# Earlier start for the gate-embedding products after the paired output projection, and a reshuffled DVE/ACT schedule for the attention-output operand sums

A Trainium2 kernel in raw Bass, reviewed for correctness before it was run.

## The reference

~~~python
import jax, jax.numpy as jnp
from jax import lax
import numpy as np
D_MODEL = 2048
BATCH = 1
SEQ = 256
DEPTH = 2
CHUNK = 64
Q_BLOCK = 128
N_A = DEPTH // 2
N_B = DEPTH - N_A
PLE_DIM = 256
RMS_EPS = 1e-6
NEG_INF = -1e30
SB_HEAD_DIM = 128
SB_HEADS = D_MODEL // SB_HEAD_DIM
SB_WIDTH = SB_HEADS * SB_HEAD_DIM
QK_NOPE_DIM = 128
QK_ROPE_DIM = 64
V_HEAD_DIM = 128
MLA_HEADS = D_MODEL // V_HEAD_DIM
Q_LORA_RANK = D_MODEL // 4
KV_LORA_RANK = D_MODEL // 4
MLA_WIDTH = MLA_HEADS * V_HEAD_DIM
QK_HEAD_DIM = QK_NOPE_DIM + QK_ROPE_DIM
ROPE_THETA = 10000.0
def rms_norm(x, g):
    xf = x.astype(jnp.float32)
    y = xf * lax.rsqrt(jnp.mean(xf * xf, axis=-1, keepdims=True) + RMS_EPS)
    return (y * g.astype(jnp.float32)).astype(x.dtype)
def rope_tables(seq_len):
    inv = 1.0 / (ROPE_THETA ** (jnp.arange(0, QK_ROPE_DIM, 2, dtype=jnp.float32) / QK_ROPE_DIM))
    ang = jnp.arange(seq_len, dtype=jnp.float32)[:, None] * inv[None, :]
    return jnp.cos(ang), jnp.sin(ang)
def apply_rope(t, cos, sin):
    tf = t.astype(jnp.float32)
    t1, t2 = jnp.split(tf, 2, axis=-1)
    return jnp.concatenate([t1 * cos - t2 * sin, t1 * sin + t2 * cos], axis=-1).astype(t.dtype)
def to_blocks(t):
    b, s = t.shape[:2]
    t = t.reshape((b, s // Q_BLOCK, Q_BLOCK) + t.shape[2:])
    return jnp.moveaxis(t, 1, 0)
def from_blocks(t):
    t = jnp.moveaxis(t, 0, 1)
    return t.reshape((t.shape[0], t.shape[1] * t.shape[2]) + t.shape[3:])
def stick_breaking_attention(q, k, v):
    s_len, dh = q.shape[1], q.shape[-1]
    scale = dh ** -0.5
    kpos = jnp.arange(s_len)
    def one_block(args):
        i, qi = args
        qpos = i * Q_BLOCK + jnp.arange(Q_BLOCK)
        z = jnp.einsum('bqhd,bkhd->bhqk', qi, k, preferred_element_type=jnp.float32) * scale
        strict = kpos[None, :] < qpos[:, None]
        log_keep = jnp.where(strict, jax.nn.log_sigmoid(-z), 0.0)
        later = lax.cumsum(log_keep, axis=3, reverse=True) - log_keep
        w = jnp.where(strict, jnp.exp(jax.nn.log_sigmoid(z) + later), 0.0)
        return jnp.einsum('bhqk,bkhd->bqhd', w.astype(v.dtype), v)
    out = lax.map(one_block, (jnp.arange(s_len // Q_BLOCK), to_blocks(q)))
    return from_blocks(out)
def mla_attention(q_nope, q_rope, k_nope, k_rope, v):
    s_len = q_nope.shape[1]
    scale = QK_HEAD_DIM ** -0.5
    kchunk = jnp.arange(s_len) // CHUNK
    def one_block(args):
        i, qn, qr = args
        qchunk = (i * Q_BLOCK + jnp.arange(Q_BLOCK)) // CHUNK
        s = (jnp.einsum('bqhd,bkhd->bhqk', qn, k_nope, preferred_element_type=jnp.float32)
             + jnp.einsum('bqhr,bkr->bhqk', qr, k_rope, preferred_element_type=jnp.float32)) * scale
        s = jnp.where(kchunk[None, :] <= qchunk[:, None], s, NEG_INF)
        prob = jax.nn.softmax(s, axis=-1)
        return jnp.einsum('bhqk,bkhd->bqhd', prob.astype(v.dtype), v)
    out = lax.map(one_block, (jnp.arange(s_len // Q_BLOCK), to_blocks(q_nope), to_blocks(q_rope)))
    return from_blocks(out)
def mixer_a(h, w_in, w_out):
    b, s, _ = h.shape
    q, k, v, g = jnp.split(h @ w_in, 4, axis=-1)
    heads = lambda t: t.reshape(b, s, SB_HEADS, SB_HEAD_DIM)
    o = stick_breaking_attention(heads(q), heads(k), heads(v)).reshape(b, s, SB_WIDTH)
    return (o * jax.nn.silu(g)) @ w_out
def shared_kv(x, kv_norm, w_dkv, kv_latent_norm, w_uk, w_uv, cos, sin):
    b, s, _ = x.shape
    ckv, k_rope = jnp.split(rms_norm(x, kv_norm) @ w_dkv, [KV_LORA_RANK], axis=-1)
    ckv = rms_norm(ckv, kv_latent_norm)
    k_nope = (ckv @ w_uk).reshape(b, s, MLA_HEADS, QK_NOPE_DIM)
    v = (ckv @ w_uv).reshape(b, s, MLA_HEADS, V_HEAD_DIM)
    k_rope = apply_rope(k_rope, cos, sin)
    return k_nope, k_rope, v
def mixer_b(h, kv, w_in, q_latent_norm, w_uq, w_out, cos, sin):
    b, s, _ = h.shape
    k_nope, k_rope, v = kv
    cq, g = jnp.split(h @ w_in, [Q_LORA_RANK], axis=-1)
    q = (rms_norm(cq, q_latent_norm) @ w_uq).reshape(b, s, MLA_HEADS, QK_HEAD_DIM)
    q_nope, q_rope = jnp.split(q, [QK_NOPE_DIM], axis=-1)
    q_rope = apply_rope(q_rope, cos[:, None, :], sin[:, None, :])
    o = mla_attention(q_nope, q_rope, k_nope, k_rope, v).reshape(b, s, MLA_WIDTH)
    return (o * jax.nn.silu(g)) @ w_out
def residual_update(x, out, g_post, p_i, w_pp, w_pg):
    x = x + rms_norm(out, g_post)
    return x + (p_i @ w_pp) * jax.nn.sigmoid(x @ w_pg)
def first_inputs(seed: int = 0) -> dict:
    key = jax.random.key(seed)
    ks = jax.random.split(key, 17)
    def w(k, shape, fan_in):
        return jax.random.normal(k, shape, jnp.float32) * fan_in ** -0.5
    def gain(k, shape):
        return 1.0 + 0.05 * jax.random.normal(k, shape, jnp.float32)
    return {
        "x": jax.random.normal(ks[0], (BATCH, SEQ, D_MODEL), jnp.float32),
        "p": jax.random.normal(ks[1], (DEPTH, BATCH, SEQ, PLE_DIM), jnp.float32),
        "norm_pre": gain(ks[2], (DEPTH, D_MODEL)),
        "norm_post": gain(ks[3], (DEPTH, D_MODEL)),
        "w_in_a": w(ks[4], (N_A, D_MODEL, 4 * SB_WIDTH), D_MODEL),
        "w_out_a": w(ks[5], (N_A, SB_WIDTH, D_MODEL), SB_WIDTH),
        "w_in_b": w(ks[6], (N_B, D_MODEL, Q_LORA_RANK + MLA_WIDTH), D_MODEL),
        "q_latent_norm": gain(ks[7], (N_B, Q_LORA_RANK)),
        "w_uq": w(ks[8], (N_B, Q_LORA_RANK, MLA_HEADS * QK_HEAD_DIM), Q_LORA_RANK),
        "w_out_b": w(ks[9], (N_B, MLA_WIDTH, D_MODEL), MLA_WIDTH),
        "kv_norm": gain(ks[10], (D_MODEL,)),
        "w_dkv": w(ks[11], (D_MODEL, KV_LORA_RANK + QK_ROPE_DIM), D_MODEL),
        "kv_latent_norm": gain(ks[12], (KV_LORA_RANK,)),
        "w_uk": w(ks[13], (KV_LORA_RANK, MLA_HEADS * QK_NOPE_DIM), KV_LORA_RANK),
        "w_uv": w(ks[14], (KV_LORA_RANK, MLA_WIDTH), KV_LORA_RANK),
        "w_ple_proj": w(ks[15], (DEPTH, PLE_DIM, D_MODEL), PLE_DIM),
        "w_ple_gate": w(ks[16], (DEPTH, D_MODEL, D_MODEL), D_MODEL),
    }
def first_block(x, p, norm_pre, norm_post, w_in_a, w_out_a, w_in_b, q_latent_norm, w_uq, w_out_b,
              kv_norm, w_dkv, kv_latent_norm, w_uk, w_uv, w_ple_proj, w_ple_gate):
    cos, sin = rope_tables(x.shape[1])
    for i in range(N_A):
        out = mixer_a(rms_norm(x, norm_pre[i]), w_in_a[i], w_out_a[i])
        x = residual_update(x, out, norm_post[i], p[i], w_ple_proj[i], w_ple_gate[i])
    kv = shared_kv(x, kv_norm, w_dkv, kv_latent_norm, w_uk, w_uv, cos, sin)
    for j in range(N_B):
        i = N_A + j
        out = mixer_b(rms_norm(x, norm_pre[i]), kv, w_in_b[j], q_latent_norm[j], w_uq[j], w_out_b[j], cos, sin)
        x = residual_update(x, out, norm_post[i], p[i], w_ple_proj[i], w_ple_gate[i])
    return x
DEPTH_2 = 1
N_META = 16
MIX_WIDTH = D_MODEL
GLA_WIDTH = MIX_WIDTH // 2
POOL_WIDTH = MIX_WIDTH - GLA_WIDTH
GLA_HEADS = 4
GLA_DV = GLA_WIDTH // GLA_HEADS
GLA_DK = GLA_DV // 2
GLA_KW = GLA_HEADS * GLA_DK
GATE_RANK = 16
GATE_TAU = 16.0
POOL_WINDOWS = (2, 4, 8, 16)
POOL_GROUPS = len(POOL_WINDOWS)
POOL_GC = POOL_WIDTH // POOL_GROUPS
D_FF = 4 * D_MODEL
EPS = 1e-6
SPLIT_POINTS = (
    GLA_KW,
    2 * GLA_KW,
    2 * GLA_KW + GLA_WIDTH,
    2 * GLA_KW + 2 * GLA_WIDTH,
    2 * GLA_KW + 2 * GLA_WIDTH + GATE_RANK,
)
D_IN = 2 * GLA_KW + 2 * GLA_WIDTH + GATE_RANK + POOL_WIDTH
def rmsnorm(x, w):
    xf = x.astype(jnp.float32)
    y = xf * lax.rsqrt(jnp.mean(xf * xf, axis=-1, keepdims=True) + EPS)
    return (y * w.astype(jnp.float32)).astype(x.dtype)
def gla_chunked(q, k, v, logg):
    B, T, H, DK = q.shape
    DV = v.shape[-1]
    N = T // CHUNK
    def chunks(a):
        return a.reshape(B, N, CHUNK, H, a.shape[-1]).transpose(0, 3, 1, 2, 4)
    q, k, v, logg = chunks(q), chunks(k), chunks(v), chunks(logg)
    G = jnp.cumsum(logg, axis=3)
    G_last = G[:, :, :, -1:, :]
    q_dec = q * jnp.exp(G)
    k_inv = k * jnp.exp(-G)
    causal = jnp.tril(jnp.ones((CHUNK, CHUNK), dtype=bool))
    scores = jnp.einsum('bhncd,bhnsd->bhncs', q_dec, k_inv)
    scores = jnp.where(causal, scores, 0.0)
    o_intra = jnp.einsum('bhncs,bhnsv->bhncv', scores, v)
    k_to_end = k * jnp.exp(G_last - G)
    dS = jnp.einsum('bhncd,bhncv->bhndv', k_to_end, v)
    decay = jnp.exp(G_last[:, :, :, 0, :])
    def step(S, inp):
        dec, ds = inp
        return dec[..., None] * S + ds, S
    S0 = jnp.zeros((B, H, DK, DV), jnp.float32)
    _, S_prev = lax.scan(step, S0, (decay.transpose(2, 0, 1, 3), dS.transpose(2, 0, 1, 3, 4)))
    S_prev = S_prev.transpose(1, 2, 0, 3, 4)
    o_inter = jnp.einsum('bhncd,bhndv->bhncv', q_dec, S_prev)
    o = o_intra + o_inter
    return o.transpose(0, 2, 3, 1, 4).reshape(B, T, H, DV)
def multiscale_pool(pu, pool_w, pool_scale):
    B, L, _ = pu.shape
    xg = pu.astype(jnp.float32).reshape(B, L, POOL_GROUPS, POOL_GC)
    cs = jnp.pad(jnp.cumsum(xg, axis=1), ((0, 0), (1, 0), (0, 0), (0, 0)))
    t = jnp.arange(L)
    win = jnp.array(POOL_WINDOWS, dtype=jnp.int32)
    lo = jnp.maximum(t[:, None] + 1 - win[None, :], 0)
    g_idx = jnp.arange(POOL_GROUPS)[None, :]
    window_sum = cs[:, 1:] - cs[:, lo, g_idx]
    count = (t[:, None] + 1 - lo).astype(jnp.float32)[None, :, :, None]
    y = window_sum / count - xg
    y = jnp.einsum('blgc,gcd->blgd', y, pool_w.astype(jnp.float32))
    return y.reshape(B, L, POOL_WIDTH) * pool_scale.astype(jnp.float32)
def hybrid_layer(h, norm1_w, w_in, gate_w2, gate_b, gla_norm_w, pool_w, pool_scale,
                 w_out, norm2_w, mlp_w1, mlp_w2):
    B, L, _ = h.shape
    u = rmsnorm(h, norm1_w)
    proj = u @ w_in
    q, k, v, r, glr, pu = jnp.split(proj, SPLIT_POINTS, axis=-1)
    g_raw = (glr @ gate_w2 + gate_b).astype(jnp.float32)
    logg = jax.nn.log_sigmoid(g_raw) / GATE_TAU
    pad = (-N_META) % CHUNK
    def heads(a, d):
        a = a.astype(jnp.float32).reshape(B, L, GLA_HEADS, d)
        return jnp.pad(a, ((0, 0), (pad, 0), (0, 0), (0, 0)))
    o = gla_chunked(heads(q, GLA_DK) * (GLA_DK ** -0.5), heads(k, GLA_DK),
                    heads(v, GLA_DV), heads(logg, GLA_DK))[:, pad:]
    o = rmsnorm(o, gla_norm_w)
    gate_out = jax.nn.silu(r.astype(jnp.float32)).reshape(B, L, GLA_HEADS, GLA_DV)
    o_gla = (o * gate_out).reshape(B, L, GLA_WIDTH)
    o_pool = multiscale_pool(pu, pool_w, pool_scale)
    mixed = jnp.concatenate([o_gla, o_pool], axis=-1).astype(h.dtype)
    h = h + mixed @ w_out
    z = rmsnorm(h, norm2_w) @ mlp_w1
    h = h + jnp.square(jax.nn.relu(z)) @ mlp_w2
    return h
def second_inputs(seed: int = 0) -> dict:
    key = jax.random.key(seed)
    ks = jax.random.split(key, 16)
    f32 = jnp.float32
    nrm = lambda k, shape, s: jax.random.normal(k, shape, f32) * s
    return {
        "x": nrm(ks[0], (BATCH, SEQ, D_MODEL), 1.0),
        "meta_tokens": nrm(ks[1], (N_META, D_MODEL), 1.0),
        "norm1_w": 1.0 + nrm(ks[2], (DEPTH_2, D_MODEL), 0.02),
        "w_in": nrm(ks[3], (DEPTH_2, D_MODEL, D_IN), D_MODEL ** -0.5),
        "gate_w2": nrm(ks[4], (DEPTH_2, GATE_RANK, GLA_KW), GATE_RANK ** -0.5),
        "gate_b": nrm(ks[5], (DEPTH_2, GLA_KW), 0.1),
        "gla_norm_w": 1.0 + nrm(ks[6], (DEPTH_2, GLA_DV), 0.02),
        "pool_w": nrm(ks[7], (DEPTH_2, POOL_GROUPS, POOL_GC, POOL_GC), POOL_GC ** -0.5),
        "pool_scale": 1.0 + nrm(ks[8], (DEPTH_2, POOL_WIDTH), 0.1),
        "w_out": nrm(ks[9], (DEPTH_2, MIX_WIDTH, D_MODEL), MIX_WIDTH ** -0.5),
        "norm2_w": 1.0 + nrm(ks[10], (DEPTH_2, D_MODEL), 0.02),
        "mlp_w1": nrm(ks[11], (DEPTH_2, D_MODEL, D_FF), D_MODEL ** -0.5),
        "mlp_w2": nrm(ks[12], (DEPTH_2, D_FF, D_MODEL), D_FF ** -0.5),
        "final_norm_w": 1.0 + nrm(ks[13], (D_MODEL,), 0.02),
    }
def second_block(x, meta_tokens, norm1_w, w_in, gate_w2, gate_b, gla_norm_w, pool_w,
              pool_scale, w_out, norm2_w, mlp_w1, mlp_w2, final_norm_w):
    B = x.shape[0]
    meta = jnp.broadcast_to(meta_tokens[None].astype(x.dtype), (B, N_META, D_MODEL))
    h = jnp.concatenate([meta, x], axis=1)
    for i in range(DEPTH_2):
        h = hybrid_layer(h, norm1_w[i], w_in[i], gate_w2[i], gate_b[i], gla_norm_w[i],
                         pool_w[i], pool_scale[i], w_out[i], norm2_w[i], mlp_w1[i], mlp_w2[i])
    h = rmsnorm(h, final_norm_w)
    return h[:, N_META:]
def setup_inputs(seed=0):
    out = dict(first_inputs(seed))
    for name, value in second_inputs(seed + 1).items():
        if name != "x":
            out[name + "_2"] = value
    return out
def reference(
    x, p, norm_pre, norm_post, w_in_a, w_out_a, w_in_b, q_latent_norm, w_uq, w_out_b, kv_norm,
    w_dkv, kv_latent_norm, w_uk, w_uv, w_ple_proj, w_ple_gate, meta_tokens_2, norm1_w_2, w_in_2,
    gate_w2_2, gate_b_2, gla_norm_w_2, pool_w_2, pool_scale_2, w_out_2, norm2_w_2, mlp_w1_2,
    mlp_w2_2, final_norm_w_2,
):
    x = first_block(
        x, p, norm_pre, norm_post, w_in_a, w_out_a, w_in_b, q_latent_norm, w_uq, w_out_b,
        kv_norm, w_dkv, kv_latent_norm, w_uk, w_uv, w_ple_proj, w_ple_gate,
    )
    return second_block(
        x, meta_tokens_2, norm1_w_2, w_in_2, gate_w2_2, gate_b_2, gla_norm_w_2, pool_w_2,
        pool_scale_2, w_out_2, norm2_w_2, mlp_w1_2, mlp_w2_2, final_norm_w_2,
    )
_drawn_inputs = setup_inputs
def setup_inputs(seed=0):
    import zlib
    import numpy as np
    out = dict(_drawn_inputs(seed))
    spreads = {}
    factors = {'norm1_w_2': 5.315,
     'gate_b_2': 6.104,
     'gla_norm_w_2': 8.0,
     'norm2_w_2': 14.298,
     'final_norm_w_2': 7.708,
     'pool_scale_2': 3.217}
    for name, (base, spread) in spreads.items():
        noise = np.random.default_rng([zlib.crc32(name.encode()), seed]).standard_normal(out[name].shape)
        drawn = base * np.exp(spread * noise) if base else spread * noise
        out[name] = __import__('jax').numpy.asarray(drawn.astype(out[name].dtype))
    for name, factor in factors.items():
        out[name] = (out[name] * factor).astype(out[name].dtype)
    return out
~~~

## The kernel before

This version passed the check below.

Parts that the change does not touch are left out, as marked.

~~~python
from contextlib import ExitStack
import numpy as np
import concourse.bass as bass
from concourse import mybir
F32 = mybir.dt.float32
F32R = mybir.dt.float32r
ALU = mybir.AluOpType
ACT = mybir.ActivationFunctionType
AX = mybir.AxisListType.X
P = 128
SEQ = 256
TT = SEQ // P
D = 2048
KT = D // P
CH = 512
NCH = D // CH
QT = CH // P
EPS = 1e-6
NEG = -1e30
HEADS = 16
HD = 128
ROPE = 64
LORA = 512
LK = LORA // P
QHEAD = HD + ROPE
CHUNK = 64
META = 16
GLA_H = 4
DK = 128
DV = 256
GKW = GLA_H * DK
GRANK = 16
TAU = 16.0
WINDOWS = (2, 4, 8, 16)
PGC = 256
DFF = 4 * D
LAST = {4: [6, 7]}
BLK = 32
FLIPPED = [("ogA", 3), ("x1", 3), ("ogB", 3), ("x3", 3), ("x5", 3)] + [(f"z{q}", c) for q in range(4) for c in range(4)]
MOVED = [(name, c) for name, cs in (("ogA", [2, 3]), ("x1", [3]), ("x2", [0, 1, 2]), ("ogB", [3]), ("x3", [3]), ("x4", [0, 1, 2]), ("x5", [0, 1, 2, 3])) for c in cs] + [(f"z{q}", c) for q in range(4) for c in range(4)]
X1_LATE = {1: [4, 5]}
OG_EARLY, OG_LATE = {6: [0, 1]}, {"ogA": {0: [2, 3]}, "ogB": {0: [2, 3], 2: [4, 5]}}
MIXED_EARLY = {7: [0, 1]}
UNIT = 1024
KVC = (LORA + ROPE) // 2
LEN = SEQ + META
LPAD = 2 * META + SEQ
RING = 4
FIRST = {1: [2, 3], 2: [4], 3: [5], 4: [6], 5: [7]}
PAIRED = DFF // D - 1
FAST = ((3, 5), (1, 3, 5))
SUMMED = sorted(set(FAST[0] + FAST[1]))
OUT_FAST = (1, 3, 5)
OUT_PAIRS = ("out_a2", "out_b2")
# ... lines 55 to 83 left out
SLOTS = HEADS // 2
# ... lines 85 to 87 left out
def constants():
# ... lines 89 to 94 left out
    parts = {
# ... lines 96 to 101 left out
        "cos_turned": np.tile(np.cos(ang).T, (4, 1)), "sin_turned": np.concatenate([-np.sin(ang).T, np.sin(ang).T] * 2, 0),
# ... lines 103 to 111 left out
def build(nc, w, const, out):
# ... lines 113 to 115 left out
    with ctx:
# ... lines 117 to 124 left out
        KB = 1024
# ... lines 126 to 249 left out
        acc = [[ctx.enter_context(nc.psum_tensor(f"acc{p}{t}", [P, CH], F32)) for t in range(TT)] for p in range(2)]
        tp = [ctx.enter_context(nc.psum_tensor(f"tp{p}", [P, CH], F32)) for p in range(2)]
        xb = [ctx.enter_context(nc.psum_tensor(f"xb{p}", [P, CH], F32)) for p in range(2)]
# ... lines 253 to 257 left out
        GC = {"pre0": 0, "pre1": 16, "kv": 32, "norm1": 48, "norm2": 64, "kvl": 80, "ql": 84, "gla": 88, "pool": 90}
        RS = {"pre0": 0, "post": 1, "pre1": 2, "kvl": 3, "ql": 4, "norm1": 5, "norm2": 0, "final": 1}
        sems = {}
        def sem(name):
            if name not in sems:
                sems[name] = ctx.enter_context(nc.semaphore(name))
# ... lines 264 to 270 left out
        NORMS = ("pre0", "post0", "pre1", "kvl", "ql", "post1", "norm1", "norm2")
# ... lines 272 to 293 left out
        OUT_SUMS = len(OUT_PAIRS) * len(OUT_FAST)
# ... lines 295 to 359 left out
        YAT = (0, 1, 0, 1)
        flat = mov[:, :].rearrange("p t i f b -> p (t i f b)").rearrange("p (f n) -> p f n", f=4)
        GLA_ROWS = [(kendT[:, :, :], kend[:, :, :]), (vT[:, 0:4, META:], vC[:, :, 0:2 * DV]), (vT[:, 4:8, META:], vC[:, :, 2 * DV:])]
# ... lines 363 to 473 left out
        def _(pe):
            b = [0]
            def product(s, j, hi, lo, r=0, rc=0, hooks={}, need=None, banks=None, behind=1, free=None):
                u, c = s.u0 + j * s.units, s.c0 + j
                bank = banks or acc[c % 2]
                if free:
                    free()
                elif c >= 2:
                    pe.wait_ge(evac_act, c - behind + rc)
# ... lines 483 to 548 left out
            X_DONE = {"x1": 0, "x2": 4, "x3": 8, "x4": 12}
# ... lines 550 to 562 left out
            pe.wait_ge(sem("x_first_in"), 16)
            for i, o in enumerate((tp[b[0] % 2], xb[1])):
                for t in range(TT):
                    mm = pe.transpose(o[:, t * P:(t + 1) * P], x[:, t, i * P:(i + 1) * P], ident)
# ... lines 567 to 593 left out
            for j in range(1, s.chunks):
                product(s, j, mhi, mlo)
            def turn_norms():
                pe.wait_ge(sem("gain_rows_in"), 8 * 16)
                batch([(gains[0:98, 0:P], 98, 0)])
            def qk_out():
                pe.wait_ge(evac_dve, S["v"].c0)
            product(S["v"], 0, mhi, mlo, hooks={6: [qk_out, turn_norms]})
            def logits(c):
                if c == 0:
# ... lines 604 to 649 left out
            for j in range(1, 4):
                product(S["v"], j, mhi, mlo, hooks=attention_of(j - 1))
            for j in range(4):
                hooks = attention_of(3 + j)
                if j == 3:
                    hooks = join(hooks, {6: [lambda: pe.wait_ge(sem("attA_o"), HEADS // 2)]}, turns("ogA", OG_EARLY))
                product(S["g"], j, mhi, mlo, hooks=hooks)
            def turn_meta():
                pe.wait_ge(sem("meta_in"), 16)
                batch([(metax[0:META, k * P:(k + 1) * P], META, k * META) for k in range(KT)])
            def pair_of_chunks(u0, n, kps, z, zs, summed, banks, bank_free, operand_ready, sums_ready):
                begun = set()
                def three(o, a, at, w_hi, w_lo, stop):
# ... lines 663 to 666 left out
                    return pe.matmul(o[:, :], a_lo[at], w_hi, start=False, stop=stop)
                def free(i, t):
                    if banks[i][t].name not in begun:
                        bank_free(i, t)
# ... lines 671 to 679 left out
                def both_tokens(uu, i, stop=False):
                    for t in range(TT):
                        free(i, t)
                        mm = three(banks[i][t], z, tokens(uu, t), *weights(uu, i), stop)
                    return mm
                def sums_products(uu):
# ... lines 686 to 692 left out
                    if n:
                        pe.wait_ge(sem("pair_sums"), 4 * n)
                    free(0, 1)
                    three(banks[0][1], z, tokens(kt, 1), t_hi[:, 3, :], t_lo[:, 3, :], False)
                    three(xb[0], zs, (slice(None), i, 0), t_hi[:, 0, :], t_lo[:, 0, :], last)
                    three(tp[1], zs, (slice(None), i, 1), t_hi[:, 2, :], t_lo[:, 2, :], last)
                    three(xb[1], zs, (slice(None), i, 2), t_hi[:, 1, :], t_lo[:, 1, :], last).then_inc(sem("quad_used"), 1)
                for kp in range(KT // 2):
                    one, two = 2 * kp, 2 * kp + 1
                    if kp in kps:
# ... lines 703 to 709 left out
                        unit_ready(two)
                        free(0, 0)
                        three(banks[0][0], z, tokens(two, 0), *weights(two, 0), False)
                        sums_ready(kp)
                        free(1, 0)
                        three(banks[1][0], zs, (slice(None), i, 3), *weights(two, 1), False).then_inc(unit_used, 1)
                        sums_products(two)
# ... lines 717 to 728 left out
                    else:
                        for uu in (one, two):
                            unit_ready(uu)
                            both_tokens(uu, 0)
                            both_tokens(uu, 1).then_inc(unit_used, 1)
                            sums_products(uu)
            def out_pair(layer):
                s = S[OUT_PAIRS[layer]]
                banks = [acc[(s.c0 + i) % 2] for i in range(2)]
                def bank_free(i, t):
                    pe.wait_ge(evac_act, s.c0 + i - 1)
                    pe.wait_ge(evac_dve, s.c0 + i - 1)
                def operand_ready(kp):
                    pass
                def sums_ready(kp):
                    pe.wait_ge(sem("zs_lo"), layer * len(OUT_FAST) + OUT_FAST.index(kp) + 1)
                    pe.wait_ge(evac_act, s.c0)
                pair_of_chunks(s.u0, layer, OUT_FAST, (bhi, blo), (og_hi, og_lo), OUT_FAST, banks, bank_free, operand_ready, sums_ready)
                pe.wait_ge(sem("pair_sums"), 4 * (layer + 1))
            def post(layer, y, x1, x2):
                ab = "ab"[layer]
                def gates_out():
                    pe.wait_ge(evac_act, gate_chunk_at(3) + 1)
                late = turns(y, OG_LATE[y])
                for hook in late.pop(0):
                    hook()
                for j in range(2):
                    product(S[f"out_{ab}"], j, bhi, blo, need=y if j == 0 else None, free=gates_out if layer and j == 0 else None, hooks=late if j == 0 else {})
                out_pair(layer)
                for j in range(4):
                    product(S[f"ple{layer}"], j, phi[:, layer], plo[:, layer])
                    if j % 2:
                        for f in (j - 1, j):
                            turn(x1, f)
                for j in range(4):
                    hooks = {} if j else turns(x1, X1_LATE)
                    if layer and j == 3:
                        hooks = join(hooks, {6: [turn_meta]})
                    product(S[f"gate{layer}"], j, *((ahi, alo) if layer else (bhi, blo)), need=x1 if j == 0 else None, hooks=hooks)
            post(0, "ogA", "x1", "x2")
            product(S["ckv"], 0, ahi, alo, need="x2", hooks=turns("x2", LAST))
            product(S["ckv"], 1, ahi, alo)
            c = S["ckv"].c0
            def turn_k_rope():
                pe.wait_ge(sem("k_roped"), 1)
                batch([(roped[:, t, :], P, t * P) for t in range(TT)])
            def kv_scaled():
                pe.wait_ge(sem("kv_scaled"), 2)
            product(S["cq"], 0, ahi, alo, hooks=join({5: [kv_scaled]}, turns_staged("ckv", {5: [0, 1]}, c + 1, c), {7: [turn_k_rope]}))
            pe.wait_ge(tp_done, BATCH["ckv", 1][0] + 1)
            s = S["uk"]
            for j in range(s.chunks):
                c, u = s.c0 + j, s.u0 + j
                pe.wait_ge(evac_act, c - 1)
                pe.wait_ge(evac_dve, c - 1)
                pe.wait_ge(lo_done, u + 1)
                for k in range(LK):
                    wc = [slice((2 * k + i) * HD, (2 * k + i + 1) * HD) for i in range(2)]
                    for i in range(2):
                        pe.matmul(acc[c % 2][i][:, :], whi[:, u % RING, wc[i]], kvT[:, k, :, :].rearrange("p i t -> p (i t)"),
                                  start=k == 0, stop=False)
# ... lines 790 to 796 left out
            for j in range(2):
                product(s, j, kvhi, kvlo)
            def query_unit(u, uu, banks):
                pe.wait_ge(lo_done, u + 1)
                slot, last = u % RING, uu == S["uq"].units - 1
                for k in range(2):
                    kt, end = 2 * uu + k, last and k == 1
                    for w_, moving, n in ((whi, cqT[:, kt, :, :].rearrange("p i t -> p (i t)"), 2 * SEQ), (wlo, cqhi[:, kt, :], SEQ)):
                        for i, o in enumerate(banks):
                            at = k * 2 * QHEAD + i * P
                            mm = pe.matmul(o[:, 0:n], w_[:, slot, at:at + P], moving, start=kt == 0 and n > SEQ, stop=end and n == SEQ)
# ... lines 808 to 843 left out
            for j in range(2):
                product(S["uv2"], j, kvhi, kvlo)
            u = S["attb"].u0
            for c in range(SLOTS):
                more = c + 1 < SLOTS
                for k, (query, uu) in enumerate(slot_units(c)):
                    if k == 0:
                        scores(c)
# ... lines 852 to 928 left out
            def columns(name, j, hooks={}):
# ... lines 930 to 935 left out
                for uu in range(s.units):
# ... lines 937 to 948 left out
                    mm.then_inc(unit_used, 1)
            product(S["q2"], 0, x4hi, x4lo, need="x4", hooks=turns("x4", LAST))
            turn_rs()
            latents()
# ... lines 953 to 958 left out
            def head_in(h):
# ... lines 960 to 974 left out
                if h == 0:
                    evacuated(S["v2"].c0 + 3)
                    for i, o in enumerate(meta_out):
                        rows = slice(i * 2 * META, i * 2 * META + META)
                        mm = pe.matmul(o, kvM[rows, 0:DK], kvM[rows, DK:], start=True, stop=True)
# ... lines 980 to 996 left out
            columns("pu", 3)
            product(S["r2"], 0, x4hi, x4lo)
            def heads_out():
                pe.wait_ge(sem("gla_o"), GLA_H)
            product(S["r2"], 1, x4hi, x4lo, hooks=join({6: [heads_out]}, turns("mixed", MIXED_EARLY)))
            pe.wait_ge(sem("pooled_lo"), 4)
            s = S["pool"]
# ... lines 1004 to 1024 left out
            for j in range(4):
                product(S["out2"], j, ahi, alo, need=None if j else "mixed", hooks={})
            def down_pair(q, j):
                s, n = S[f"down{q}"], 2 * q + j
# ... lines 1029 to 1036 left out
                def sums_ready(kp):
                    pe.wait_ge(sem("zs_lo"), summed_before(q, kp) + 1)
                pair_of_chunks(s.u0 + j * s.units, len(OUT_PAIRS) + n, FAST[j], (ahi, alo), (zs_hi, zs_lo), SUMMED, acc, bank_free, operand_ready, sums_ready)
            for q in range(DFF // D):
                for j in range(4):
                    def up_bank_out(j=j, q=q):
# ... lines 1043 to 1046 left out
                        else:
                            evacuated(S["out2"].c0 + 2 + j)
                            if j:
                                pe.wait_ge(sem("norm_ssum"), NORMS.index("norm2") + 1)
                    product(S[f"up{q}"], j, x5hi, x5lo, need=None if q or j else "x5", free=up_bank_out)
                if q < PAIRED:
                    for j in range(2):
                        down_pair(q, j)
            s = S[f"down{PAIRED}"]
            for j in range(3):
                def bank_out(j=j):
                    if j < 2:
                        pe.wait_ge(sem("up_relu"), TT * (4 * PAIRED + 3 + j))
                    else:
                        pe.wait_ge(sem("down_x0"), j - 1)
                product(s, j, ahi, alo, free=bank_out, need=None if j else f"z{PAIRED}")
            c, u, half = s.c0 + 3, s.u0 + 3 * s.units, s.units // 2
            pe.wait_ge(sem("down_x0"), 2)
# ... lines 1065 to 1082 left out
        def _(act):
            ptr = [0]
            def first_product_out(n, u):
                act.wait_ge(unit_used, u + 1)
                if n >= len(OUT_PAIRS) + 2:
                    act.wait_ge(sem("pair_x"), 2 * (n - len(OUT_PAIRS) - 1))
                act.activation(shared_of(n)[0][:, 0, :], tp[0][:, :], ACT.Copy).then_inc(sem("p1_out"), 1)
            def quad_rounded(g):
# ... lines 1091 to 1185 left out
            for f in range(3):
                if f == 0:
                    n, k = BATCH["x0", 0]
                    act.wait_ge(tp_full, n + 1)
                    for i, done in enumerate((sem("first_half"), tp_hi)):
                        act.activation(mhi[:, i, :], (tp[n % 2], xb[1])[i][:, 0:SEQ], ACT.Copy,
                                       scale=gcol[:, GC["pre0"] + i:GC["pre0"] + i + 1]).then_inc(done, 1)
                    act.wait_ge(raw_full[0], raw_count(0))
                    for k, done in enumerate((sem("first_hi"), hi_done)):
                        c = slice(k * CH, (k + 1) * CH)
                        act.activation(whi[:, 0, c], raw[:, 0, c], ACT.Copy).then_inc(done, 1)
# ... lines 1197 to 1202 left out
            for uu in range(1, s.units):
                if uu < 6:
                    hi_batch("x0", uu + 2, mhi, GC["pre0"])
                else:
                    n = BATCH["p", uu - 6][0]
                    act.wait_ge(tp_full, n + 1)
                    act.activation(phi[:, uu - 6], tp[n % 2][:, :].rearrange("p (i t) -> p i t", i=2), ACT.Copy).then_inc(tp_hi, 1)
                split_to(s.u0 + uu + 3)
                if uu % 2 == 0:
# ... lines 1212 to 1262 left out
            act.wait_ge(sem("tab_in"), 16)
            for i, name in enumerate(("suffix", "ones")):
                act.activation(sums_of[:, i, :], const_of(name), ACT.Copy).then_inc(sem("suffix_rounded"), 1)
            for j in range(4):
# ... lines 1267 to 1280 left out
            def meta_in():
                act.wait_ge(sem("meta_in"), 16)
                for i in range(4):
                    n = sq[0]
                    sq[0] += 1
                    act.wait_ge(sem("squares"), n - 1)
                    act.activation(xb[n % 2][0:META, 0:CH], metax[0:META, i * CH:(i + 1) * CH], ACT.Square,
                                   accum_out=ssqM[0:META, i:i + 1]).then_inc(sem("squares"), 1)
                act.wait_ge(sem("meta_scaled"), 1)
                act.activation(lhi[:, :, 0:META], scaledM[:, :, :], ACT.Copy).then_inc(tp_hi, 1)
                act.wait_ge(sem("latents_in"), 32)
                act.activation(gwT[:, :, 0:GRANK], graw[:, :, :], ACT.Copy).then_inc(sem("latents_hi"), 1)
            def meta_root():
                act.wait_ge(sem("metan_ssum"), 1)
                act.activation(rootM[0:META, :], ssumM[0:META, :], ACT.Sqrt, scale=1.0 / D, bias=eps[0:META, 0:1]).then_inc(sem("metan_root"), 1)
            def og_hi_of(y):
                hooks = {}
                if (y, 2) in MOVED:
                    hooks = join(hooks, {1: [lambda: hi_moved(y, 2, bhi)]})
                if (y, 3) in FLIPPED:
                    hooks = join(hooks, {(2 + q if (y, 2) in MOVED else 1 + 2 * q): [lambda q=q: bands_moved(y, 3, q, 1)] for q in range(2)}, {4: [lambda: hi_moved(y, 3, bhi)]})
                return hooks
            def og_rounded(layer, k):
                act.wait_ge(sem("og_summed"), layer * len(OUT_FAST) + k + 1)
                act.activation(og_hi[:, k], og_sum[:, k % 2], ACT.Copy).then_inc(sem("zs_hi"), 1)
            def post(layer, y, x1, x2, gain, norms):
                s = S[f"out_{'ab'[layer]}"]
                for j in range(2):
                    p = (s.c0 + j) % 2
                    along(s, j, join(his(y, bhi, None, OG_LATE[y]), og_hi_of(y)) if j == 0 else
                          {uu: [lambda k=k: og_rounded(layer, k)] for k, uu in enumerate((3, 6))})
                    ended(s, j)
                    act.wait_ge(sem("squares"), sq[0])
                    if j:
                        act.wait_ge(evac_act, s.c0 + j)
                    act.activation(xb[0][:, 0:CH], acc[p][0][:, :], ACT.Square, accum_out=ssq[:, 0, j:j + 1]).then_inc(sem("post_squared"), 1)
                    act.wait_ge(sem("post_gained"), 2 * layer + j + 1)
                    act.activation(xb[1][:, 0:CH], acc[p][1][:, :], ACT.Square, accum_out=ssq[:, 1, j:j + 1]).then_inc(evac_act, 1)
                s2 = S[OUT_PAIRS[layer]]
                u = s2.u0 + 2 * OUT_FAST[-1]
                along(s2, 0, {2: [lambda: og_rounded(layer, 2)], 2 * OUT_FAST[-1] + 1: [lambda: first_product_out(layer, u)]})
                for i in range(2):
                    if i:
                        act.activation(root[:, TT:TT + 1], eps_col, ACT.Sqrt).then_inc(sem("sqrt_ready"), 1)
                    act.wait_ge(evac_act, s2.c0 + i)
                    for t in range(TT):
                        act.wait_ge(sem("out_sum"), 4 * layer + 2 * i + t + 1)
                        m = act.activation(xb[t][:, 0:CH], stg[:, i, t, :], ACT.Square, accum_out=ssq[:, t, 2 + i:3 + i])
                    m.then_inc(evac_act, 1)
                act.wait_ge(sem("sqrt_ready"), layer + 1)
                act.wait_ge(evac_act, s.c0 + 4)
                sqrt_of(f"post{layer}")
                s = S[f"ple{layer}"]
                for j in range(4):
                    p = (s.c0 + j) % 2
                    split_to(s.u0 + j + 4)
                    if j % 2:
                        for f in (j - 1, j):
                            hi_batch(x1, f, ahi if layer else bhi)
                    ended(s, j)
                    for t in range(TT):
# ... lines 1342 to 1518 left out
            columns("k2", 1, kT[:, 2, :], {3: [exps_from_start]})
            for j, hooks in enumerate(({2: [exps_to_end]}, rows_moved(0), rows_moved(1), {})):
                columns("v2", j, vT[:, 2 * j, :], hooks)
            def head_out(h):
# ... lines 1523 to 1533 left out
            def heads_root():
                act.wait_ge(sem("squares"), sq[0])
                act.activation(root[:, :], ssum[:, :], ACT.Sqrt, scale=1.0 / DV, bias=eps_col).then_inc(sem("gla_root"), 1)
            for j, hooks in enumerate((rows_moved(2), {1: [lambda: head_out(0)], 3: [lambda: head_out(1)]},
                                       {1: [lambda: head_out(2)], 3: [lambda: head_out(3)]}, {1: [heads_root]})):
                columns("pu", j, put[j][:, 0, :], hooks)
# ... lines 1540 to 1597 left out
            for q in range(DFF // D):
# ... lines 1599 to 1615 left out
                for j in range(2 if q < PAIRED else 0):
                    uu = 2 * FAST[j][-1]
                    along(s, j, join({} if j else z_hi(q, 3), {uu + 1: [lambda n=2 * q + j, u=s.u0 + j * s.units + uu: first_product_out(len(OUT_PAIRS) + n, u)]}))
                for j in range(4 if q == PAIRED else 0):
                    along(s, j, {} if j else z_hi(q, 3))
# ... lines 1621 to 1638 left out
        def _(dve):
# ... lines 1640 to 1669 left out
            def product_sums(n):
                a, c = shared_of(n)
                dve.wait_ge(sem("p1_out"), n + 1)
                if n > len(OUT_PAIRS):
                    dve.wait_ge(sem("pair_x"), 2 * (n - len(OUT_PAIRS)))
                dve.wait_ge(sem("quad_used"), sums_up_to(n))
                dve.tensor_tensor(c[:, 1, :], a[:, 0, :], tp[1][:, :], ALU.add).then_inc(sem("pair_sums"), 1)
# ... lines 1677 to 1781 left out
            for f in range(3):
                if f == 0:
                    n, k = BATCH["x0", 0]
                    for i, (ready, count) in enumerate(((sem("first_half"), 1), (tp_hi, k + 1))):
                        dve.wait_ge(ready, count)
                        g = GC["pre0"] + i
                        m = dve.scalar_tensor_tensor(out=mlo[:, i, :], in0=(tp[n % 2], xb[1])[i][:, 0:SEQ], scalar=gcol[:, g:g + 1],
                                                     in1=mhi[:, i, :].bitcast(F32), op0=ALU.mult, op1=ALU.subtract)
                    m.then_inc(tp_done, 1)
                    for k, (ready, done) in enumerate(((sem("first_hi"), sem("first_lo")), (hi_done, lo_done))):
                        c = slice(k * CH, (k + 1) * CH)
                        dve.wait_ge(ready, 1)
# ... lines 1794 to 1799 left out
            for uu in range(1, s.units):
                if uu < 6:
                    lo_batch("x0", uu + 2, mhi, mlo, GC["pre0"])
                else:
                    n, k = BATCH["p", uu - 6]
                    dve.wait_ge(tp_hi, k + 1)
                    dve.tensor_tensor(plo[:, uu - 6], bank(n), phi[:, uu - 6].bitcast(F32), ALU.subtract).then_inc(tp_done, 1)
                split_to(s.u0 + uu + 3)
            norm_of("pre0")
# ... lines 1809 to 1897 left out
            def og_lo_of(y):
                hooks = {}
                if (y, 2) in MOVED:
                    hooks = join(hooks, {1: [lambda: lo_moved(y, 2, bhi, blo)]})
                if (y, 3) in FLIPPED:
                    hooks = join(hooks, {(q if (y, 2) in MOVED else 2 * q - 3): [lambda q=q: blocks_turned(y, 3, q)] for q in (2, 3)}, {4: [lambda: lo_moved(y, 3, bhi, blo)]})
                return hooks
            def og_summed(layer, k):
                n, kt = 6 * (layer * len(OUT_FAST) + k), 2 * OUT_FAST[k]
                a11, a12, a21, a22 = (b_parts[:, :, kt + f, t * P:(t + 1) * P].bitcast(F32) for t in range(TT) for f in range(2))
                to = og_sum[:, k % 2]
                dve.wait_ge(sem("split_lo"), MOVED.index(("ogB" if layer else "ogA", 3)) + 1)
                dve.tensor_tensor(og_two[:, :, :], a21, a22, ALU.subtract).then_inc(sem("og_step"), 1)
                dve.wait_ge(sem("og_step"), n + 1)
                dve.tensor_tensor(to[:, 0, :], og_two[:, 0, :], og_two[:, 1, :], ALU.add).then_inc(sem("og_step"), 1)
                dve.wait_ge(sem("og_step"), n + 2)
                dve.tensor_tensor(og_two[:, :, :], a11, a21, ALU.subtract).then_inc(sem("og_step"), 1)
                dve.tensor_tensor(to[:, 1, :], to[:, 0, :], a11[:, 0, :], ALU.subtract)
                dve.wait_ge(sem("og_step"), n + 3)
                dve.tensor_tensor(to[:, 2, :], og_two[:, 0, :], og_two[:, 1, :], ALU.add).then_inc(sem("og_step"), 1)
                dve.wait_ge(sem("og_step"), n + 4)
                dve.tensor_tensor(to[:, 1, :], to[:, 1, :], a11[:, 1, :], ALU.subtract).then_inc(sem("og_step"), 1)
                dve.wait_ge(sem("og_step"), n + 5)
                dve.tensor_tensor(og_two[:, 0, :], to[:, 1, :], a12[:, 0, :], ALU.add).then_inc(sem("og_step"), 1)
                dve.wait_ge(sem("og_step"), n + 6)
                dve.tensor_tensor(to[:, 3, :], og_two[:, 0, :], a12[:, 1, :], ALU.add).then_inc(sem("og_summed"), 1)
            def og_split(layer, k):
                dve.wait_ge(sem("zs_hi"), layer * len(OUT_FAST) + k + 1)
                dve.tensor_tensor(og_lo[:, k], og_sum[:, k % 2], og_hi[:, k].bitcast(F32), ALU.subtract).then_inc(sem("zs_lo"), 1)
            def out_summed(layer, i):
                s, n = S[OUT_PAIRS[layer]], 4 * layer + 2 * i
                if i:
                    ended(s, 0)
                else:
                    dve.wait_ge(sem("pair_half"), layer + 1)
                    dve.wait_ge(sem("pair_sums"), 4 * (layer + 1))
                for t in range(TT):
                    dve.tensor_tensor(stg[:, i, t, :], acc[(s.c0 + i) % 2][t][:, :], shared_of(layer)[t][:, i, :], ALU.add).then_inc(sem("out_sum"), 1)
                dve.wait_ge(sem("out_sum"), n + 2)
                cols = slice((2 + i) * CH, (3 + i) * CH)
                dve.tensor_tensor(nat[:, :, cols], stg[:, i], gains[:, None, cols].to_broadcast((P, TT, CH)), ALU.mult).then_inc(evac_dve, 1)
            def post(layer, y, x1, x2, gain, norms):
                s = S[f"out_{'ab'[layer]}"]
                for j in range(2):
                    p = (s.c0 + j) % 2
                    along(s, j, join(los(y, bhi, blo, None, OG_LATE[y]), og_lo_of(y)) if j == 0 else
                          {1: [lambda: og_summed(layer, 0)], 4: [lambda: og_summed(layer, 1)], 5: [lambda: og_split(layer, 0)], 7: [lambda: og_split(layer, 1)]})
                    ended(s, j)
                    if j == 0:
                        dve.wait_ge(sem("post_in"), 16 * (layer + 1))
                    cols = slice(j * CH, (j + 1) * CH)
                    dve.tensor_tensor(nat[:, 1, cols], acc[p][1][:, :], gains[:, cols], ALU.mult).then_inc(sem("post_gained"), 1)
                    dve.wait_ge(sem("post_squared"), 2 * layer + j + 1)
                    dve.tensor_tensor(nat[:, 0, cols], acc[p][0][:, :], gains[:, cols], ALU.mult).then_inc(evac_dve, 1)
                along(S[OUT_PAIRS[layer]], 0, {0: [lambda: og_summed(layer, 2)], 4: [lambda: og_split(layer, 2)],
                                               14: [lambda: product_sums(layer), lambda: more_sums(layer), lambda: last_sum(layer), lambda: out_summed(layer, 0)],
                                               15: [lambda: out_summed(layer, 1)]})
                dve.wait_ge(evac_act, s.c0 + 4)
                dve.tensor_reduce(ssum[:, 0:TT], ssq[:, :, 0:4], AX, ALU.add).then_inc(sem("norm_ssum"), 1)
                inverse_root(f"post{layer}")
                dve.wait_ge(evac_dve, s.c0 + 4)
                dve.wait_ge(sem("norm_rs"), NORMS.index(f"post{layer}") + 1)
                s = S[f"ple{layer}"]
                for j in range(4):
                    cols = slice(j * CH, (j + 1) * CH)
                    for t, done in enumerate((evac_dve, x_done)):
                        dve.scalar_tensor_tensor(out=x[:, t, cols], in0=nat[:, t, cols], scalar=rs[:, RS["post"], t:t + 1],
                                                 in1=x[:, t, cols], op0=ALU.mult, op1=ALU.add).then_inc(done, 1)
                    if j % 2:
                        for f in (j - 1, j):
                            lo_batch(x1, f, *((ahi, alo) if layer else (bhi, blo)))
                    split_to(s.u0 + j + 4)
                dve.wait_ge(x_done, 8 * layer + 4)
                flipped(x, 3, 1)
                s = S[f"gate{layer}"]
                for j in range(4):
                    c, p = s.c0 + j, (s.c0 + j) % 2
                    hooks = join(moves(x2, j - 1), {6: [lambda j=j: lo_moved(x2, j - 1, x4hi if layer else ahi, x4lo if layer else alo, gain)]}) if j else join(los(x1, ahi if layer else bhi, alo if layer else blo, None, X1_LATE),
                                                                    {q - 1: [lambda q=q: blocks_turned(x1, 3, q)] for q in (2, 3)},
                                                                    {3: [lambda: lo_moved(x1, 3, ahi if layer else bhi, alo if layer else blo)]})
                    along(s, j, join(hooks, {6: [meta_in], 7: [meta_rs]}) if layer and j == 3 else hooks)
                    dve.wait_ge(evac_act, c + 1)
                    cols = slice(j * CH, (j + 1) * CH)
                    dve.tensor_tensor(pp[:, :, cols], pp[:, :, cols], stg[:, p, :, :], ALU.mult).then_inc(evac_dve, 1)
                    if layer == 0 and j == 3:
                        split_to(S["ckv"].u0 + 4)
                    dve.wait_ge(evac_dve, c + 1)
                    dve.tensor_tensor(x[:, :, cols], x[:, :, cols], pp[:, :, cols], ALU.add).then_inc(x_done, 1)
# ... lines 1986 to 2076 left out
            def scores_out(c):
                for i in range(2):
                    h = 2 * c + i
                    dve.wait_ge(sem("attB_s"), h + 1)
                    if c:
                        dve.wait_ge(sem("attB_t"), h - 1)
                    for t, cols in enumerate((slice(0, P), slice(P, 3 * P))):
                        dve.scalar_tensor_tensor(out=sB[:, i, cols], in0=xb[i][:, cols], scalar=rs[:, RS["ql"], TT + t:TT + t + 1],
                                                 in1=const_of("chunk_neg")[:, cols], op0=ALU.mult, op1=ALU.add).then_inc(sem("attB_m"), 1)
# ... lines 2086 to 2105 left out
            for c in range(SLOTS):
                more = c + 1 < SLOTS
                scores_out(c)
                for k, (query, uu) in enumerate(slot_units(c)):
                    split_to(u + 4)
                    u += 1
# ... lines 2112 to 2219 left out
            columns("k2", 1, kT[:, 2, :], kT[:, 3, :], sem("kT"), {0: [log_gates], 1: [lambda: queries_band(2)], 2: [lambda: queries_band(3)]})
            for j, hooks in enumerate(({1: [keys_from_start, decayed_queries_out], 3: [keys_to_end, lambda: rows_flipped(0)]},
                                       {1: [lambda: rows_band(0)]},
                                       {0: [lambda: rows_flipped(1)], 1: [lambda: rows_band(1)]}, {})):
# ... lines 2224 to 2227 left out
            def head_in(h):
# ... lines 2229 to 2236 left out
                if h == 0:
                    for i, o in enumerate(meta_out):
                        dve.tensor_copy(metas[:, i, :], o).then_inc(sem("metas_out"), 1)
                    dve.wait_ge(sem("metas_out"), GLA_H)
                st = state[:, h % 2]
                for n, (src, half) in enumerate(((xb[0], 0), (xb[1], 0), (xb[0], 1))):
                    if n:
                        dve.wait_ge(sem("gla_step"), 2 * h + n)
# ... lines 2245 to 2280 left out
            def lo_pooled(g):
                dve.wait_ge(sem("pooled_hi"), g + 1)
                dve.tensor_tensor(ylo[:, 2 * g:2 * g + 2, :], run[YAT[g]][:, :, META:], yhi[:, 2 * g:2 * g + 2, :].bitcast(F32),
                                  ALU.subtract).then_inc(sem("pooled_lo"), 1)
            for j, hooks in enumerate(({0: [lambda: rows_flipped(2)], 1: [lambda: turned_out("kvM", 0, kvM[:, :]), lambda: rows_band(2)], 2: [lambda: head_in(0)]},
                                       {1: [lambda: head_in(1)], 3: [lambda: head_in(2)]}, {1: [lambda: head_in(3)]}, {2: [heads_rs]})):
                columns("pu", j, None, put[j][:, 1, :], None, hooks)
# ... lines 2288 to 2352 left out
            def tokens_added(n, t):
                cols, sums = slice(n % 2 * UNIT, (n % 2 + 1) * UNIT), shared_of(len(OUT_PAIRS) + n)[t]
                dve.wait_ge(sem("pair_sums"), 4 * (len(OUT_PAIRS) + n + 1))
                dve.wait_ge(sem("down_d"), 4 * (n + 1))
                dve.tensor_tensor(x[:, t, cols], x[:, t, cols], sums[:, :, :].rearrange("p i n -> p (i n)"), ALU.add).then_inc(sem("pair_x"), 1)
# ... lines 2358 to 2361 left out
            def chunk_added(q, j, i):
# ... lines 2363 to 2365 left out
                else:
                    dve.wait_ge(sem("pair_half"), len(OUT_PAIRS) + n + 1)
                    if q:
                        dve.wait_ge(sem("pair_x"), 2 * (n - 1))
# ... lines 2370 to 2427 left out
        def _(pool):
            pool.wait_ge(sem("out_sum"), TT * 2)
            pool.memset(krlo[:, :, :].bitcast(F32), 0.0).then_inc(sem("filled"), 1)
            pool.wait_ge(sem("attB_o"), SLOTS)
# ... lines 2432 to 2439 left out
_INS = ["x", "p", "norm_pre", "norm_post", "w_in_a", "w_out_a", "w_in_b", "q_latent_norm", "w_uq", "w_out_b", "kv_norm",
# ... lines 2441 to 2443 left out
def kernel(**inputs):
# ... lines 2445 to 2450 left out
    for name in _INS:
        a = _np.ascontiguousarray(inputs[name])
        arrays[f"in_{name}"] = a
        w[name] = nc.dram_tensor(f"in_{name}", a.shape, _mybir.dt.from_np(a.dtype), kind="ExternalInput").ap()
    table, _ = constants()
    arrays["tables"] = table
    const = nc.dram_tensor("tables", table.shape, F32, kind="ExternalInput").ap()
    out = nc.dram_tensor("out_0", (1, SEQ, D), F32, kind="ExternalOutput").ap()
# ... lines 2459 to 2462 left out
~~~

## The change

The change shortens the stretch between the paired output projection and the `ple` products. TensorE now starts the first two `ple` chunks once VectorE has added up the `acc` banks of the matching output chunk, without waiting for the square and gain steps. VectorE adds both output chunks first and applies the post-norm gain afterwards in a separate `out_gained`. The three `og_summed` calls are packed into the second ordinary output chunk, so the third operand sum is ready before the pair begins.

~~~diff
--- before.py
+++ after.py
@@ -755,9 +755,11 @@
                 for j in range(2):
                     product(S[f"out_{ab}"], j, bhi, blo, need=y if j == 0 else None, free=gates_out if layer and j == 0 else None, hooks=late if j == 0 else {})
                 out_pair(layer)
                 for j in range(4):
-                    product(S[f"ple{layer}"], j, phi[:, layer], plo[:, layer])
+                    def out_bank_read(j=j):
+                        pe.wait_ge(sem("out_sum"), 4 * layer + 2 * j + 2)
+                    product(S[f"ple{layer}"], j, phi[:, layer], plo[:, layer], free=out_bank_read if j < 2 else None)
                     if j % 2:
                         for f in (j - 1, j):
                             turn(x1, f)
                 for j in range(4):
@@ -1307,9 +1309,9 @@
                 s = S[f"out_{'ab'[layer]}"]
                 for j in range(2):
                     p = (s.c0 + j) % 2
                     along(s, j, join(his(y, bhi, None, OG_LATE[y]), og_hi_of(y)) if j == 0 else
-                          {uu: [lambda k=k: og_rounded(layer, k)] for k, uu in enumerate((3, 6))})
+                          {uu: [lambda k=k: og_rounded(layer, k)] for k, uu in enumerate((3, 5))})
                     ended(s, j)
                     act.wait_ge(sem("squares"), sq[0])
                     if j:
                         act.wait_ge(evac_act, s.c0 + j)
@@ -1924,35 +1926,40 @@
             def og_split(layer, k):
                 dve.wait_ge(sem("zs_hi"), layer * len(OUT_FAST) + k + 1)
                 dve.tensor_tensor(og_lo[:, k], og_sum[:, k % 2], og_hi[:, k].bitcast(F32), ALU.subtract).then_inc(sem("zs_lo"), 1)
             def out_summed(layer, i):
-                s, n = S[OUT_PAIRS[layer]], 4 * layer + 2 * i
+                s = S[OUT_PAIRS[layer]]
                 if i:
                     ended(s, 0)
                 else:
                     dve.wait_ge(sem("pair_half"), layer + 1)
                     dve.wait_ge(sem("pair_sums"), 4 * (layer + 1))
                 for t in range(TT):
                     dve.tensor_tensor(stg[:, i, t, :], acc[(s.c0 + i) % 2][t][:, :], shared_of(layer)[t][:, i, :], ALU.add).then_inc(sem("out_sum"), 1)
-                dve.wait_ge(sem("out_sum"), n + 2)
+            def out_gained(layer, i):
+                s = S[OUT_PAIRS[layer]]
+                dve.wait_ge(sem("out_sum"), 4 * layer + 2 * i + 2)
                 cols = slice((2 + i) * CH, (3 + i) * CH)
                 dve.tensor_tensor(nat[:, :, cols], stg[:, i], gains[:, None, cols].to_broadcast((P, TT, CH)), ALU.mult).then_inc(evac_dve, 1)
             def post(layer, y, x1, x2, gain, norms):
                 s = S[f"out_{'ab'[layer]}"]
                 for j in range(2):
                     p = (s.c0 + j) % 2
                     along(s, j, join(los(y, bhi, blo, None, OG_LATE[y]), og_lo_of(y)) if j == 0 else
-                          {1: [lambda: og_summed(layer, 0)], 4: [lambda: og_summed(layer, 1)], 5: [lambda: og_split(layer, 0)], 7: [lambda: og_split(layer, 1)]})
+                          {1: [lambda: og_summed(layer, 0)], 3: [lambda: og_summed(layer, 1)], 4: [lambda: og_split(layer, 0)],
+                           5: [lambda: og_summed(layer, 2)], 7: [lambda: og_split(layer, 1)]})
                     ended(s, j)
                     if j == 0:
                         dve.wait_ge(sem("post_in"), 16 * (layer + 1))
                     cols = slice(j * CH, (j + 1) * CH)
                     dve.tensor_tensor(nat[:, 1, cols], acc[p][1][:, :], gains[:, cols], ALU.mult).then_inc(sem("post_gained"), 1)
                     dve.wait_ge(sem("post_squared"), 2 * layer + j + 1)
                     dve.tensor_tensor(nat[:, 0, cols], acc[p][0][:, :], gains[:, cols], ALU.mult).then_inc(evac_dve, 1)
-                along(S[OUT_PAIRS[layer]], 0, {0: [lambda: og_summed(layer, 2)], 4: [lambda: og_split(layer, 2)],
+                along(S[OUT_PAIRS[layer]], 0, {4: [lambda: og_split(layer, 2)],
                                                14: [lambda: product_sums(layer), lambda: more_sums(layer), lambda: last_sum(layer), lambda: out_summed(layer, 0)],
                                                15: [lambda: out_summed(layer, 1)]})
+                for i in range(2):
+                    out_gained(layer, i)
                 dve.wait_ge(evac_act, s.c0 + 4)
                 dve.tensor_reduce(ssum[:, 0:TT], ssq[:, :, 0:4], AX, ALU.add).then_inc(sem("norm_ssum"), 1)
                 inverse_root(f"post{layer}")
                 dve.wait_ge(evac_dve, s.c0 + 4)
~~~

## The check

The check is the build for the chip, then a run in the instruction-level simulator with its race detector on. The run must end, and the outputs must be finite and agree with the reference within bounds. The ways it can end:

A. it passes
B. a data race: two accesses to the same memory (SBUF, PSUM or DRAM) that nothing orders, a PSUM bank conflict among them
C. a semaphore race: a wait that different increments can meet, or an increment or clear that is not ordered with a wait and can change what the wait sees
D. deadlock or hang: instructions wait on each other for ever, whether the build finds the cycle, the simulator stops, or the run times out
E. NaN or inf turns up in an output or on the way
F. wrong values: finite, but they differ from the reference by more than the check allows
G. a read of memory that was never written or still holds another tile's data, or an access out of bounds
H. the build refuses the kernel: no space, an operand or instruction that the hardware rules do not allow, or a check of the builder such as low-precision accumulation
I. the chip stops the program with an error

## The review, before the run

**`acc` banks.** `out_summed(layer, i)` is the only reader of `acc[(s.c0 + i) % 2]` in the pair. ScalarE squares `stg`, not the banks. Each `i` raises `out_sum` by 2 and each layer by 4. The new wait `4 * layer + 2 * j + 2` is therefore met exactly when both token banks of chunk `j` are read. The `ple` chunks have the same parity as the pair chunks. Safe.

**What the dropped waits also covered.** `ple` chunk 2 still takes the ordinary `evac_act`/`evac_dve` waits. Later uses of `xb` are therefore still behind the squares. The `tp` banks are behind `pair_sums`, and the `x1` turns need `x`, which follows the norm. Weight slots keep their `lo_done`/`unit_used` protocol. Safe.

**`out_gained`.** It waits for `out_sum` 2 and 4 (plus 4 per layer) and still raises `evac_dve` twice, in order. Nothing inside the pair waits for those increments. `stg[:, 0]` and `stg[:, 1]` are disjoint. The pool's wait for `out_sum` 4 keeps its meaning. Safe.

**Deadlock.** ACT at unit 3 needs sum 0 (DVE unit 1), and ACT at unit 5 needs sum 1 (DVE unit 3). DVE at unit 4 needs `zs_hi` 1 (ACT unit 3), and at unit 7 `zs_hi` 2 (ACT unit 5). In the pair, ACT unit 2 precedes DVE unit 4. No cycle.

**`og_sum`.** Sum 2 reuses slot 0. `og_split(layer, 0)` now sits at unit 4, before sum 2 at unit 5, and has waited for `zs_hi`, so ACT's read is over. Its own read is finished before slot 0 is written, because step 2 of `og_summed` waits for `og_step` `n + 1`. Safe.

**`og_step` counts.** There are six increments per call and `n = 6 * (...)`. The call order is still 0, 1, 2. Safe.

**Inputs of sum 2.** The `split_lo` wait and `ended` of the first output chunk cover `b_parts`. Safe.

**`og_two`, the place that deserves least trust.** There is one copy for all calls. The last instruction of a call reads `og_two[:, 0, :]` and raises only `og_summed`. The next call's first instruction overwrites `og_two[:, :, :]`. Its only wait before that is the long-satisfied `split_lo`; the `og_step` wait comes after the write.

Previously sum 0 was at unit 1, ACT's `og_rounded(0)` at unit 3 and sum 1 at unit 4. If both engines order splits and hooks alike in `along`, a weight split on DVE between those points waits for an ACT split that follows `og_rounded(0)`. That ACT instruction had waited for `og_summed`, so the read was transitively finished. Sum 2 came only after `ended(s, 1)`.

Now sum 1 is at unit 3, the same unit as `og_rounded(0)`. The DVE split before it need only match an ACT split issued ahead of that hook. Sum 2 at unit 5 stands likewise to `og_rounded(1)` at unit 5. The `zs_hi` wait at unit 4 proves only sum 0, not sum 1's last read. The ring's `unit_used` values at those units concern weights split before the sum. No semaphore therefore orders the last read of one call before the first write of the next.

Both are DVE instructions, so the numbers would very likely be right. The question is whether the detector accepts queue order for a write after a read. The surrounding code suggests it does not: `product_sums` waits for DVE's own `pair_x` before overwriting what appears to be the shared buffer that `tokens_added` read, and ACT waits for its own `squares` before rewriting a scratch bank. Inside `og_summed`, each overwrite of `og_two` also follows an `og_step` wait. If `along` runs hooks before splits on ACT and after them on DVE, the order survives; that body is not shown.

**Numerics, shapes.** Arithmetic is unchanged.

Chances: A 44%, B 47%, C 2%, D 2%, E 1%, F 2%, G 1%, H 1%, I 0%.

Forecast: B.

## The result

The version failed with a data race.

~~~text
RaceCondition: Single-core race (core 0)
WRITE(og_two_146) without proper synchronization with prior op READ(og_two_146) which is DVE instruction #328, but this WRITE is only synchronized with DVE instructions through #327.
Prior Instruction I-16990 : DVE TensorTensor wait:S[og_step]>=6 out=[dt.float32@og_sum_145_set+384:[[1024, 128], [1, 128]]] in=[dt.float32@og_two_146_set:[[256, 128], [1, 128]], dt.float32@b_parts_58_set+4864:[[8192, 128], [1, 128]]] op=AluOpType.add  update:S[og_summed]++1
Current Instruction I-16996 : DVE TensorTensor wait:S[split_lo]>=2 out=[dt.float32@og_two_146_set:[[256, 128], [1, 256]]] in=[dt.float32@b_parts_58_set+1664:[[8192, 128], [4096, 2], [1, 128]], dt.float32@b_parts_58_set+1920:[[8192, 128], [4096, 2], [1, 128]]] op=AluOpType.subtract  update:S[og_step]++1
~~~

## The repair

A later version passed the same check. Against the failing version:

~~~diff
--- before.py
+++ after.py
@@ -1903,18 +1903,20 @@
                     hooks = join(hooks, {1: [lambda: lo_moved(y, 2, bhi, blo)]})
                 if (y, 3) in FLIPPED:
                     hooks = join(hooks, {(q if (y, 2) in MOVED else 2 * q - 3): [lambda q=q: blocks_turned(y, 3, q)] for q in (2, 3)}, {4: [lambda: lo_moved(y, 3, bhi, blo)]})
                 return hooks
             def og_summed(layer, k):
                 n, kt = 6 * (layer * len(OUT_FAST) + k), 2 * OUT_FAST[k]
                 a11, a12, a21, a22 = (b_parts[:, :, kt + f, t * P:(t + 1) * P].bitcast(F32) for t in range(TT) for f in range(2))
                 to = og_sum[:, k % 2]
                 dve.wait_ge(sem("split_lo"), MOVED.index(("ogB" if layer else "ogA", 3)) + 1)
+                if n:
+                    dve.wait_ge(sem("og_summed"), n // 6)
                 dve.tensor_tensor(og_two[:, :, :], a21, a22, ALU.subtract).then_inc(sem("og_step"), 1)
                 dve.wait_ge(sem("og_step"), n + 1)
                 dve.tensor_tensor(to[:, 0, :], og_two[:, 0, :], og_two[:, 1, :], ALU.add).then_inc(sem("og_step"), 1)
                 dve.wait_ge(sem("og_step"), n + 2)
                 dve.tensor_tensor(og_two[:, :, :], a11, a21, ALU.subtract).then_inc(sem("og_step"), 1)
                 dve.tensor_tensor(to[:, 1, :], to[:, 0, :], a11[:, 0, :], ALU.subtract)
                 dve.wait_ge(sem("og_step"), n + 3)
                 dve.tensor_tensor(to[:, 2, :], og_two[:, 0, :], og_two[:, 1, :], ALU.add).then_inc(sem("og_step"), 1)
                 dve.wait_ge(sem("og_step"), n + 4)
~~~

## Why

**What raced.** The two instructions in the message can be counted out from the code.

- The prior instruction waits `S[og_step]>=6`. In `og_summed` the last wait is `n + 6`, so `n` is 0, which is layer 0, `k` 0.
- Its output `og_sum+384` is row 3 of slot 0, and its `b_parts` operand at 4864 is 4096 + 3 * 256, the second half of `a12` for `kt` 2. It is therefore the closing line, `to[:, 3, :], og_two[:, 0, :], a12[:, 1, :]`, whose only increment is `og_summed`.
- The current instruction waits `S[split_lo]>=2` and reads `b_parts` at 1664 and 1920. These are 6 * 256 + 128 and 7 * 256 + 128, which are `a21` and `a22` for `kt` 6. That is the first line of the call for layer 0, `k` 1, and it writes all of `og_two`.

**Why the checker objects.** `og_two` has one copy for all calls. Inside a call, each overwrite of it follows an `og_step` wait. Between calls nothing explicit exists. The closing read does not raise `og_step`, and the next call's first write waits only for `split_lo`. The wait for `og_step` 6 covers the step before the closing read. This fits the message that the write is synchronised "only ... through #327" while the read is #328.

**What the change did.** The missing wait was already missing in the version that passed. There, sum 0 was at unit 1, `og_rounded(layer, 0)` at unit 3 on ScalarE and sum 1 at unit 4 on VectorE. ScalarE's rounding waits for `og_summed`. A later VectorE wait on ScalarE work would carry the order back, and it must have come before sum 1. The change put sum 1 at unit 3, and the borrowed order was gone. The exact instruction that lent it is inside `along`, which is not printed, so that step is inferred.

The change removed a second, visible cover. Before, sum 2 came after `og_split(layer, 1)`, whose `zs_hi` wait implies that ScalarE had seen sum 1 finished. Now sum 2 is at unit 5 and that split at unit 7. The `og_split` at unit 4 waits only for the first rounding. Whether sum 1 to sum 2 would also have been reported is not run, because the message names only the first pair. Across layers, `og_split(layer, 2)` still comes between, with its own `zs_hi` wait.

**The repair.** The lines are `if n:` and `dve.wait_ge(sem("og_summed"), n // 6)`. Each call raises `og_summed` once, so `n // 6` is the number of calls before this one: 1 and 2 in layer 0, then 3, 4 and 5 in layer 1. The wait therefore holds the first write until the previous call's closing read has completed. This is a real ordering, not a silencing of the check. It also makes the order on `og_two` between calls independent of where the hooks are placed; the reuse of an `og_sum` slot still depends on the position of `og_split`. The first call has no predecessor and skips the wait.

The repair keeps every other line of the change, and that version passed. The `out_bank_read` wait for `ple`, the split of `out_summed` into `out_gained`, the move of `og_rounded` from unit 6 to 5 and the new hook positions need no further change.

**Not settled.** Moving sum 1 back to unit 4 alone is not run. It would leave the pair of sum 1 and sum 2 resting on whatever `along` happens to order.

## On a chip

Nothing shown proves harm on a chip. The Trainium skill's PSUM page calls VectorE's queue strict FIFO, so the closing read is issued before the next call's write and would very likely take its inputs first. The VectorE page measures stale data only for an unsynchronised read after a write, not for this write after a read, so the hazard is unmeasured rather than excluded.

## The review in hindsight

The forecast was right, and the review named the buffer, the closing read and the write that follows it. The deciding step was the observation that the last instruction of a call "raises only `og_summed`" while the next call's "only wait before that is the long-satisfied `split_lo`". It then compared hook positions: sum 1 had moved to unit 3, level with `og_rounded(0)`. It also inferred from other same-engine waits in the kernel that queue order would not satisfy the detector, which the message bears out.

One part of the history was weaker than it could have been. For the old order of sum 2 it says "Sum 2 came only after `ended(s, 1)`". The printed code gives a stronger reason: `og_split(layer, 1)` stood at unit 7 before it and waited for a rounding that had itself waited for `og_summed`. Naming that lost wait would have given a second ground for the forecast, and one that leans less on the unprinted `along`. The near-even split between A and B reflects that dependence fairly.

## What to carry to other kernels

When a helper with one shared scratch buffer is moved to earlier slots in a schedule, check its last read in one call against its first write in the next, even if both run on the same engine. The semaphore that counts steps inside the call may not count that last read. An earlier pass may have rested on order borrowed through another engine, which a one-slot move can remove. Check for a wait at the call's entry on a count that the previous call's last read of the buffer raises; that orders this buffer without help from the schedule, and every other buffer that the call reuses needs its own check.
